# A change to a kernel

A Trainium2 kernel in Tile. Each change is traced through the code before it is run; then its result is given, and at the end why.

## The inputs

From the reference program:

~~~python
D_MODEL = 1024
BATCH = 1
SEQ = 512
DEPTH = 2
HEAD_DIM = 64
ATTN_GROUPS = ((128, 1), (512, 4), (2048, 16))
N_GROUPS = len(ATTN_GROUPS)
HEADS_PER_GROUP = 6
N_ATTN_HEADS = N_GROUPS * HEADS_PER_GROUP
ATTN_WIDTH = N_ATTN_HEADS * HEAD_DIM
ATTN_OUT_WIDTH = HEADS_PER_GROUP * HEAD_DIM
NUM_BUCKETS = 32
MAX_DISTANCE = 2048
RET_HEADS = 4
RET_QK_DIM = 256
RET_V_DIM = 2 * RET_QK_DIM
RET_QK_WIDTH = RET_HEADS * RET_QK_DIM
RET_V_WIDTH = RET_HEADS * RET_V_DIM
RET_CHUNK = 128
ROPE_BASE = 10000.0
D_FF = -(-8 * D_MODEL // (3 * 256)) * 256
ALPHA = (2 * DEPTH) ** 0.25
BETA = (8 * DEPTH) ** -0.25
LN_EPS = 1e-5
GN_EPS = 1e-5
SPLIT_SIZES = (ATTN_WIDTH, ATTN_WIDTH, ATTN_WIDTH,
               RET_QK_WIDTH, RET_QK_WIDTH, RET_V_WIDTH, RET_V_WIDTH,
               D_MODEL, D_MODEL)
IN_COLS = sum(SPLIT_SIZES)
SPLIT_POINTS = tuple(int(v) for v in np.cumsum(SPLIT_SIZES)[:-1])
kernel_name = "hybrid_dilated_attn_retention_deepnorm"
def setup_inputs(seed: int = 0) -> dict:
    key = jax.random.key(seed)
    ks = jax.random.split(key, 14)
    f32 = jnp.float32
    def nrm(k, shape, scale):
        return jax.random.normal(k, shape, f32) * scale
    return {
        "x": nrm(ks[0], (BATCH, SEQ, D_MODEL), 1.0),
        "rel_bias": nrm(ks[1], (NUM_BUCKETS, N_ATTN_HEADS), 0.2),
        "w_in": nrm(ks[2], (DEPTH, D_MODEL, IN_COLS), D_MODEL ** -0.5),
        "b_in": nrm(ks[3], (DEPTH, IN_COLS), 0.02),
        "w_attn_proj": nrm(ks[4], (DEPTH, ATTN_OUT_WIDTH, D_MODEL), BETA * ATTN_OUT_WIDTH ** -0.5),
        "w_ret_proj": nrm(ks[5], (DEPTH, RET_V_WIDTH, D_MODEL), BETA * RET_V_WIDTH ** -0.5),
        "w_out": nrm(ks[6], (DEPTH, D_MODEL, D_MODEL), BETA * D_MODEL ** -0.5),
        "ln1_g": 1.0 + nrm(ks[7], (DEPTH, D_MODEL), 0.02),
        "ln1_b": nrm(ks[8], (DEPTH, D_MODEL), 0.02),
        "w_ffn_gate": nrm(ks[9], (DEPTH, D_MODEL, D_FF), D_MODEL ** -0.5),
        "w_ffn_up": nrm(ks[10], (DEPTH, D_MODEL, D_FF), D_MODEL ** -0.5),
        "w_ffn_down": nrm(ks[11], (DEPTH, D_FF, D_MODEL), BETA * D_FF ** -0.5),
        "ln2_g": 1.0 + nrm(ks[12], (DEPTH, D_MODEL), 0.02),
        "ln2_b": nrm(ks[13], (DEPTH, D_MODEL), 0.02),
    }
def setup_inputs(seed=0):
    import zlib
    import numpy as np
    out = dict(_drawn_inputs(seed))
    spreads = {}
    factors = {'rel_bias': 8.0, 'b_in': 8.0}
    for name, (base, spread) in spreads.items():
        noise = np.random.default_rng([zlib.crc32(name.encode()), seed]).standard_normal(out[name].shape)
        drawn = base * np.exp(spread * noise) if base else spread * noise
        out[name] = __import__('jax').numpy.asarray(drawn.astype(out[name].dtype))
    for name, factor in factors.items():
        out[name] = (out[name] * factor).astype(out[name].dtype)
    return out
~~~

## The kernel

This version passes the check below. Parts that the changes do not touch are left out, as marked.

~~~python
import math
from collections import deque
from contextlib import ExitStack
import numpy as np
import concourse.bass as bass
import concourse.tile as tile
from concourse import mybir
from concourse._compat import with_exitstack
F32 = mybir.dt.float32
F32R = mybir.dt.float32r
I32 = mybir.dt.int32
AF = mybir.ActivationFunctionType
ALU = mybir.AluOpType
PSUM = bass.MemoryType.PSUM
DRAM = bass.MemoryType.DRAM
P = 128
S = 512
D = 1024
KD = D // P
NI = S // P
DEPTH = 2
HD = 64
HPG = 6
NG = 3
GW = HPG * HD
AW = NG * GW
NB = 32
MAXD = 2048
RH = 4
RQ = 256
RV = 512
FF = 2816
COLS = 11648
C_QA, C_KA, C_VA = 0, AW, 2 * AW
C_QR = 3 * AW
C_KR = C_QR + RH * RQ
C_VR = C_KR + RH * RQ
C_GR = C_VR + RH * RV
C_GA = C_GR + RH * RV
C_GB = C_GA + D
# ... lines 41 to 45 left out
BK = 32
FPARTS = ((0, 8), (8, 16), (16, 22))
HB = {"A11": 0, "A12": 1, "A22": 2, "S2": 3, "S3": 4, "S4": 5, "S1": 6}
@with_exitstack
def hybrid_kernel(ctx, tc, x, rel_bias, w_in, b_in, w_attn_proj, w_ret_proj, w_out,
                  ln1_g, ln1_b, w_ffn_gate, w_ffn_up, w_ffn_down, ln2_g, ln2_b,
                  c_cos, c_sin, c_dec, c_hot, c_id, out):
    nc = tc.nc
    pe, act, dve, pool = nc.tensor, nc.scalar, nc.vector, nc.gpsimd
    keep = ctx.enter_context(tc.tile_pool(name="keep", bufs=1))
    wp = ctx.enter_context(tc.tile_pool(name="wp", bufs=4))
    wk = ctx.enter_context(tc.tile_pool(name="wk", bufs=6))
    sm = ctx.enter_context(tc.tile_pool(name="sm", bufs=4, side="right"))
    rawp = ctx.enter_context(tc.tile_pool(name="rawp", bufs=8, side="right"))
    drp = ctx.enter_context(tc.tile_pool(name="drp", bufs=1, space=DRAM))
# ... lines 61 to 67 stand in the diff
    xl = keep.tile([P, KD, S], F32R, name="xl")
    xs = keep.tile([P, 4, 2, 4, 256], F32R, name="xs")
    dve.memset(mhalf, -0.5)
    def stage(name, bufs=1, side="left"):
        return tc.tile_pool(name=name, bufs=bufs, side=side, reuse_waits="tile")
    def mm(ps, a, b, start, stop):
        pe.matmul(ps, lhsT=a, rhs=b, start=start, stop=stop, skip_group_check=True)
    def mm3(ps, ah, al, bh, bl, start, stop):
        mm(ps, ah, bh, start, False)
        mm(ps, ah, bl, False, False)
        mm(ps, al, bh, False, stop)
    def psum(name="px"):
        return psm.tile([P, S], F32, tag="mm", name=name)
    def hilo(src, hi, lo):
        act.copy(out=hi, in_=src)
        dve.tensor_tensor(out=lo, in0=src, in1=hi.bitcast(F32), op=ALU.subtract)
    def raw(name="raw"):
        return rawp.tile([P, 1024], F32, tag="raw", name=name)
    def work(name):
        return wk.tile([P, S], F32, tag="w2", name=name)
    def rows(w):
        return w.rearrange("(k p) c -> p k c", p=P)
    def view(t, a, b):
        return t[:, :a * b].rearrange("p (a b) -> p a b", a=a)
    def load(src, a, b):
        v = view(raw(), a, b)
        for v_, s_ in pieces(v, src):
            nc.sync.dma_start(v_, s_)
        return v
# ... lines 97 to 101 left out
    def unit(v):
        a, b = v.shape[1], v.shape[2]
        h = view(wp.tile([P, 1024], F32R, tag="whi", name="whi"), a, b)
        l = view(wp.tile([P, 1024], F32R, tag="wlo", name="wlo"), a, b)
        hilo(v, h, l)
        return h, l
# ... lines 108 to 122 left out
        for _ in range(3):
# ... lines 124 to 127 left out
    side, rate, credit, awaited = deque(), [1.0], [0.0], [0] * NI
    def tick(us):
        if side:
            credit[0] += rate[0] * us
            while side and credit[0] >= 1.0:
                credit[0] -= 1.0
                side.popleft()()
    def pace(us):
        rate[0], credit[0] = len(side) / us, 0.0
    def drain():
        while side:
            side.popleft()()
    def nothing():
        pass
    def need(*tiles):
        while any(awaited[i] for i in tiles):
            side.popleft()()
    STEP = 0.68
    def to_xT(src, i, cp, late=None):
# ... lines 147 to 165 left out
        (a11, a12), (a21, a22) = cp
# ... lines 167 to 176 left out
        for hf in range(2):
# ... lines 178 to 187 left out
        out_ = [tuple(view(wp.tile([P, 1024], F32R, tag=t, name=t), 4, 256) for t in ("whi", "wlo")) for _ in vs]
        parts = [(hf, slice(q * P, (q + 1) * P), cc) for q, cc in enumerate((c, c2)) for hf in range(2)]
        for hf, cs, cc in parts:
# ... lines 191 to 197 left out
        cs = slice(q * P, (q + 1) * P)
# ... lines 199 to 201 left out
        ps = psum("ps")
# ... lines 203 to 208 left out
        pss = [psum("ps") for _ in tiles]
# ... lines 210 to 218 left out
    def xstat(units, n, st, evict, token_outer=False, toks=range(NI)):
        ks = [(u, kk) for u in units for kk in range(u[0].shape[1])]
# ... lines 221 to 234 left out
    def tail_units(raws):
        out_ = []
        for j, r in enumerate(raws):
            v = xs[:, j].rearrange("p h k t -> p h (k t)").rearrange("p h (a b) -> p h a b", a=2)
            hilo(r, v[:, 0], v[:, 1])
            out_.append((v[:, 0], v[:, 1]))
        return out_
    ORDER = ((1, "A11", "B11"), (2, "A12", "B21"), (5, "S1", "P1"), (3, "S4", "B22"),
             (6, "S2", "P2"), (7, "S3", "P3"), (4, "A22", "P4"))
    CHAIN = {1: "A", 6: "A", 7: "A", 4: "A", 2: "X", 5: "C", 3: "C"}
    FIRST = (1, 2, 5)
    WIDE = tuple(ORDER[i] for i in (0, 2, 4, 1, 5, 3, 6))
    WIDE1 = tuple(ORDER[i] for i in (0, 1, 2, 4, 3, 5, 6))
    class Right:
        def __init__(self, src, shapes, order=ORDER, loads=("B11", "B21", "P1", "P3", "B22"), adds=True):
            self.src, self.shapes, self.order, self.loads, self.adds, self.t = src, shapes, order, loads, adds, {}
        def load(self, *names):
            for n in names:
                if (n, 0) in self.t:
                    continue
                for u, (a, b) in enumerate(self.shapes):
                    r = self.t[n, u] = load(self.src({"P1": "B11", "P3": "B12"}.get(n, n), u), a, b)
                    if n in ("P1", "P3"):
                        pool.dma_start(r, self.src({"P1": "B12", "P3": "B22"}[n], u), accum_op=ALU.add)
# ... lines 259 to 262 left out
                h = view(wp.tile([P, 1024], F32R, tag="whi", name="whi"), a, b)
# ... lines 264 to 282 left out
                    dve.tensor_tensor(out=r, in0=r, in1=self.t["B22" if n == "P2" else "B21", u], op=ALU.add)
# ... lines 284 to 291 left out
    def pair_right(w1, w2, c, order=WIDE):
        def src(b, u):
            k = 4 if b[1] == "2" else 0
            return (w2 if b[2] == "2" else w1)[:, k:k + 4, c:c + 256]
        return Right(src, [(4, 256)], order, ("B11", "P1", "B22", "P3", "B21"))
    def x_left(an, j, ts_):
# ... lines 298 to 304 left out
    def tall(right, n, left, ev, bias_=None):
        ps = {}
        for (i, an, bn), units in zip(ORDER, right.operands()):
            ks = [(u, k) for u in units for k in range(u[0].shape[1])]
            c = CHAIN[i]
            for a in range(2):
# ... lines 311 to 317 left out
                ts_ = slice(a * P, (a + 1) * P)
                for j, ((h, l), k) in enumerate(ks):
                    p_ = ps[c, a]
                    ah, al = left(an, j, ts_)
# ... lines 322 to 330 left out
    def wide(right, left, ev):
        ps = {}
        for (i, an, bn), ((h, l),) in zip(right.order, right.operands()):
            c = CHAIN[i]
            if i in FIRST:
                ps[c] = psum("ps")
            for q in range(2):
                cs = slice(q * P, (q + 1) * P)
                for k in range(4):
                    ah, al = left(an, k, slice(0, 256))
                    mm3(ps[c][:, q * 256:(q + 1) * 256], h[:, k, cs], l[:, k, cs], ah, al,
                        i in FIRST and q == 0 and k == 0, k == 3)
                    tick(STEP / 2)
            ev(i, ps[c])
    def run(g):
        for _ in g:
            pass
    def halves(w, k0, nk, c1, c2, n):
        def src(b, u):
            k = k0 + (sum(nk) if b[1] == "2" else 0) + sum(nk[:u])
            c = c1 if b[2] == "1" else c2
            return w[:, k:k + nk[u], c:c + n]
# ... lines 353 to 370 stand in the diff
            e = slice(BK, 2 * BK)
            dve.tensor_tensor(out=bh[e], in0=r[e], in1=bh[e].bitcast(F32), op=ALU.subtract)
        return make
    def biased(right, n, row, left, right_done):
        sn = {}
        def ev(i, a, ps):
            if i in (1, 5, 6):
                sn[i, a] = work("sn")[:, :n]
                act.copy(out=sn[i, a], in_=ps)
            elif i == 2:
                left(a, ps, sn[1, a])
            elif i == 3:
                dve.tensor_tensor(out=sn[6, a], in0=ps, in1=sn[6, a], op=ALU.subtract)
                right_done(a, sn[6, a])
            elif i == 7:
                dve.tensor_tensor(out=sn[5, a], in0=sn[5, a], in1=ps, op=ALU.subtract)
                right_done(2 + a, sn[5, a])
            elif i == 4:
                left(2 + a, ps, None)
        return tall(right, n, x_left, ev, row)
    bias_d = drp.tile([HPG, L0 + 2 * L1], F32, name="bias_d")
# ... lines 392 to 398 stand in the diff
        dve.memset(tab[NB:NB + 1], NEG)
        pool.dma_start(tab[:NB], rel_bias)
        parts = ((0, 0, L0), (1, L0, L1), (2, L0 + L1, L1))
        for g, o, n in parts:
            pool.dma_start(hots[g][:NB + 1, :n], c_hot[:, o:o + n])
        def one(g, o, n):
            hot = hots[g]
            px = psum()
            mm(px[:HPG, :n], tab[:, g * HPG:(g + 1) * HPG], hot[:NB + 1, :n], True, True)
            bv = work("bv")
            dve.tensor_copy(bv[:HPG, :n], px[:HPG, :n])
            pool.dma_start(bias_d[:, o:o + n], bv[:HPG, :n])
        ops = [lambda a=a: one(*a) for a in parts]
# ... lines 412 to 417 left out
    def attention_pair(hp, qk, v, yp, bias, yaT):
# ... lines 419 to 443 left out
        def turn(i):
            pxs, ss, j0 = wrk[i]
            for od in range(2):
                j1 = j0 if od == 0 else 0
                px = pxs[od].rearrange("p (h c) -> p h c", h=2)
                for hh in range(2):
                    for j in range(j1, 2):
                        pe.transpose(px[:, hh, j * P:(j + 1) * P], ss[od][:, hh, j * P:(j + 1) * P], ident)
                act.copy(out=ss[od][:, :, j1 * P:], in_=px[:, :, j1 * P:])
            latest["sT"] = ss[1]
        def values(i):
            pxs, sTs, j0 = wrk.pop(i)
            px = pxs[0]
            for od in range(2):
                j1 = j0 if od == 0 else 0
                vs = (v[i - 1][:, 0] if i else None, v[i][:, 0]) if od == 0 else (v[i][:, 1], v[i][:, 2])
                for j in range(j1, 2):
                    for hh in range(2):
                        cs = slice(hh * HD, (hh + 1) * HD)
# ... lines 463 to 500 left out
        def turn_weights(od):
            px = weights[od] = psum()
            for i in range(NI):
                pe.transpose(px[:, i * P:(i + 1) * P], wide_[od][:, i * P:(i + 1) * P], ident)
        def combine(od):
# ... lines 506 to 508 left out
            else:
                dve.tensor_tensor(out=yo, in0=yo, in1=weights[od], op=ALU.mult)
                yr = yaT[:, hp].rearrange("p (l r) -> p r l", r=4)
# ... lines 512 to 521 left out
    VB = 288
    NQ = AW // P
    bTs, bQs = [], []
    for ly in range(DEPTH):
        bQs.append(sm.tile([P, NQ], F32, tag="bQ", name="bQ", bufs=2))
        bTs.append(sm.tile([P, COLS // P], F32, tag="bT", name="bT", bufs=2))
    def bias_cols(ly, braw):
        n = COLS // P
        px = psum()
        pe.transpose(px[:, :n], braw, ident[:n, :n])
        dve.tensor_copy(bTs[ly], px[:, :n])
        act.mul(out=bQs[ly], in_=px[:, C_QA // P:C_QA // P + NQ], mul=HD ** -0.5)
    def layer(ly, cp):
        w_l = rows(w_in[ly])
        b_l = b_in[ly]
        bT = bTs[ly]
        def bcol(c):
# ... lines 539 to 545 stand in the diff
        cos = csp.tile([P, S], F32, name="cos")
        sin = csp.tile([P, S], F32, name="sin")
        def slot(name="op", dt=F32R):
            return opp.tile([P, 2, S], dt, tag="op", name=name)
        def turned(t, ts_, hi, lo):
            n = t.shape[2]
            s = view(work("rs"), 2, n)
            cs, sn_ = (a[:, ts_].unsqueeze(1).to_broadcast([P, 2, n]) for a in (cos, sin))
            dve.tensor_tensor(out=s, in0=t, in1=sn_, op=ALU.mult)
            dve.tensor_tensor(out=t, in0=t, in1=cs, op=ALU.mult)
            dve.tensor_tensor(out=t[:, 0], in0=t[:, 0], in1=s[:, 1], op=ALU.subtract)
            dve.tensor_tensor(out=t[:, 1], in0=t[:, 1], in1=s[:, 0], op=ALU.add)
            hilo(t, hi[:, :, ts_], lo[:, :, ts_])
        def rotary(h):
            cq, ck = C_QR + h * RQ, C_KR + h * RQ
            for n_ in "qk":
# ... lines 562 to 568 left out
            def ev(i, ps):
                p2 = ps.rearrange("p (q t) -> p q t", q=2)
# ... lines 571 to 586 left out
        def ret_values_gates(h):
# ... lines 588 to 591 left out
            def left(i, ps, s):
                if s is not None:
                    dve.tensor_tensor(out=s, in0=ps, in1=s, op=ALU.add)
                vr[i] = slot("vr")
                hilo(ps if s is None else s, vr[i][:, 0], vr[i][:, 1])
# ... lines 597 to 599 left out
        with stage("attn") as ap_, stage("attw", 4) as aw:
# ... lines 601 to 622 left out
                def put(v, j, half):
                    for e, (hp, g) in enumerate(pairs):
                        bs = (bQs[ly], bT)[j]
                        c = (0, C_KA // P)[j] + (g * GW + hp * P) // P
                        o_, i_ = qk[hp, g][:, j], v[:, e]
                        if g:
                            o_ = o_.rearrange("p (r l) -> p r l", r=4)[:, :, half * 64:half * 64 + 64]
                            i_ = i_.rearrange("p (l r) -> p r l", r=4)
                        else:
                            o_ = o_[:, half * 256:half * 256 + 256]
                        act.activation(out=o_, in_=i_, func=AF.Identity, bias=bs[:, c:c + 1], scale=(HD ** -0.5, 1.0)[j])
# ... lines 634 to 650 left out
            if ly == 0:
# ... lines 652 to 661 left out
                parts = [[tuple(view(wp.tile([P, 1024], F32R, tag=t, name=t), 4, 256) for t in ("whi", "wlo"))
                          for hf in range(2)] for g in range(2)]
# ... lines 664 to 678 left out
                vecs = bias_vectors([aw.tile([P, S], F32, tag="bias", name="hot") for _ in range(NG)])
# ... lines 680 to 683 left out
                pss = [psum("ps") for _ in tiles]
# ... lines 685 to 692 left out
                def copies():
                    for f in late:
                        f()
                    late.clear()
# ... lines 697 to 714 left out
                drain()
# ... lines 716 to 722 left out
            if ly:
                pss = wstat_halves([(us, j) for us in us0 for j in range(2)])
                drain()
# ... lines 726 to 731 left out
            for t in range(2):
                c1, c2 = C_VA + t * VB, C_VA + (2 + t) * VB
                def put(i, s, c):
                    nc.sync.dma_start(v_d[i * P:(i + 1) * P, c - C_VA:c - C_VA + VB], s)
                def left(i, ps, s, c1=c1):
                    if s is None:
                        s = work("sn")[:, :VB]
                        act.copy(out=s, in_=ps)
                    else:
                        dve.tensor_tensor(out=s, in0=ps, in1=s, op=ALU.add)
                    put(i, s, c1)
                run(biased(halves(w_l, 0, (2, 2), c1, c2, VB), VB, va_row(ly, t),
                           left, lambda i, s, c2=c2: put(i, s, c2)))
            drain()
# ... lines 746 to 748 left out
                    b = aw.tile([P, 2, 2 * P], F32, tag="bias", name="bias")
# ... lines 750 to 766 left out
            bias, tail = {}, []
            load_bias(0)
            for hp in range(HPG // 2):
# ... lines 770 to 776 left out
                if hp == 1:
                    us = qk_units(2, 2)
                    qk_slot(2, 2)
                    qk_put(2, 2, 0, wstat(us, 0))
                drain()
                ops, t_ = attention_pair(hp, [qk[hp, g] for g in range(NG)], load_v(hp), outputs_last if hp == HPG // 2 - 1 else outputs_, bias, yaT)
# ... lines 783 to 787 left out
                for at, f in zip((31, 30, 28, 22, 20, 18, 13, 12, 3), reversed(tail)):
                    ops.insert(at, f)
                side.extend([nothing] * (3, 3, 8)[hp] + ops)
                tail = t_
                pace(25 if hp < 2 else 32)
            n = [nothing]
            side.extend(n * 3 + tail[:1] + n * 8 + tail[1:3] + n * 2 + tail[3:4] + n * 2 + tail[4:5] + n + tail[5:6])
            pace(42)
            rotary(0)
            vg = ret_values_gates(0)
# ... lines 798 to 804 stand in the diff
                heads[h]["p"] = [rp.tile([P, 2, S - j * P], F32R, tag=f"p{j}", name="pj") for j in range(NI)]
                def one(j):
                    n = S - j * P
                    ps = psum()[:, :n]
                    for d in range(2):
                        (kh, kl), (qh, ql) = ([t_[:, d] for t_ in heads[h][n_]] for n_ in "kq")
                        ks = slice(j * P, (j + 1) * P)
                        mm3(ps, kh[:, ks], kl[:, ks], qh[:, j * P:], ql[:, j * P:], d == 0, d == 1)
                    t = work("pt")
                    dve.tensor_tensor(out=t[:, :n], in0=ps, in1=dec[:, :n], op=ALU.mult)
                    sl = heads[h]["p"][j]
                    hilo(t[:, :n], sl[:, 0], sl[:, 1])
                return [lambda j=j: one(j) for j in range(NI)]
            def ret_outputs(h):
                ys = {}
                mv = sm.tile([P, NI, 2], F32, tag="mv4", name="mv", bufs=2)
                def one(i):
# ... lines 822 to 829 left out
                    y = ys[i] = rp.tile([P, RV], F32, tag="yb", name="yb", bufs=4)
# ... lines 831 to 835 left out
                def turn(i):
                    px = psum()
                    for t in range(NI):
                        pe.transpose(px[:, t * P:(t + 1) * P], ys[i][:, t * P:(t + 1) * P], ident)
                    o_ = work("yt")
                    act.copy(out=o_, in_=px)
                    act.dma_start(y_d[h * RV:(h + 1) * RV, i * P:(i + 1) * P].rearrange("(t p) s -> p t s", p=P),
                                  o_.rearrange("p (t s) -> p t s", t=NI))
# ... lines 844 to 848 left out
            for h in range(RH):
                if h:
                    side.extend(ops)
                    pace(18)
                    rotary(h)
                    drain()
                    vg = ret_values_gates(h)
                    side.extend(turns)
                ops = ret_scores(h)
                if h:
                    side.extend([nothing] + ops)
                else:
                    side.extend([nothing] + ops + tail[6:7] + [nothing] * 2 + tail[7:8] + [nothing] + tail[8:] + [nothing])
                pace(15 if h == 0 else 32)
                run(vg)
                drain()
                ops, turns = ret_outputs(h)
# ... lines 866 to 939 stand in the diff
            lnp[:] = [t[:, n * D:(n + 1) * D] for n in range(2)]
# ... lines 941 to 947 stand in the diff
            rs = rstd_of(mv[:, 1:2])
            dve.scalar_tensor_tensor(out=xi, in0=xi, scalar=mv[:, 0:1], in1=g_, op0=ALU.subtract, op1=ALU.mult)
            n = D if dst is None else D // 2
            for c in range(0, D, n):
                o_ = xi[:, c:c + n]
                dve.scalar_tensor_tensor(out=o_, in0=o_, scalar=rs, in1=b_[:, c:c + n], op0=ALU.mult, op1=ALU.add)
# ... lines 954 to 1010 stand in the diff
        cp = []
        def h_put(o_, v, c, step):
            e = c + step * (v.shape[1] - 1) + 1
            hilo(v, o_[:, c:e:step, 0], o_[:, c:e:step, 1])
        def h_sums(o_, a11, a12, a21, a22):
            h_put(o_, a22.unsqueeze(1), HB["A22"], 1)
            dve.tensor_tensor(out=a22, in0=a21, in1=a22, op=ALU.subtract)
            dve.tensor_tensor(out=a21, in0=a11, in1=a21, op=ALU.subtract)
            dve.tensor_tensor(out=a11, in0=a22, in1=a11, op=ALU.subtract)
            dve.tensor_tensor(out=a12, in0=a11, in1=a12, op=ALU.add)
        def ffn_plain(f, o_):
            ug, uu = pair_units(wg_l, f * P), pair_units(wu_l, f * P)
            pgs = wstat_halves([(u, e) for u in (ug, uu) for e in range(2)])
            drain()
            side.extend(x_sums(xc))
            pace(8)
            ts = []
# ... lines 1028 to 1037 left out
        def ffn_pair(f, o_, sums):
            sn = {}
            def ev(i, ps):
                p2 = ps.rearrange("p (q t) -> p q t", q=2)
# ... lines 1042 to 1055 left out
                elif i == 4:
                    v, v0 = sn[5], sn[6]
                    dve.tensor_tensor(out=v, in0=v, in1=p2, op=ALU.mult)
                    if sums:
                        h_sums(o_, v0[:, 0], v0[:, 1], v[:, 0], v[:, 1])
                        h_put(o_, v, HB["S3"], 2)
                        h_put(o_, v0, HB["S2"], 2)
                    else:
                        h_put(o_, v, 2, 1)
            wide(pair_right(wu_l, wg_l, f * P, WIDE1 if f == 2 else WIDE), x_left, ev)
        def down_blocks(f0, f1, ht, first):
            nk = (2,) * ((f1 - f0) // 4)
            def src(b, u):
                k = f0 + (b[1] == "2") + 4 * u
                c = (b[2] == "2") * 512
                return wd_l[:, k:k + 3:2, c:c + 512]
            def left(an, j, ts_):
# ... lines 1073 to 1079 stand in the diff
                    dve.tensor_tensor(out=o_, in0=o_, in1=v, op=op)
            def ev(i, a, ps):
                v = ps
                if i in (5, 6, 7):
                    v = work("sn")
                    act.copy(out=v, in_=ps)
                if i in (1, 2):
                    add(a, 0, v, i == 1)
                elif i == 4:
                    add(2 + a, 0, v, True)
                elif i == 5:
                    add(2 + a, 1, v, True)
                elif i == 7:
                    add(2 + a, 1, v, False, ALU.subtract)
                elif i == 6:
# ... lines 1095 to 1098 left out
        for part, (f0, f1) in enumerate(FPARTS):
            last = part == len(FPARTS) - 1
            ht = []
            for f in range(f0, f1, 2):
                ht.append(fo.tile([P, 7, 2, 256], F32R, tag="op", name="ht"))
# ... lines 1104 to 1107 left out
                if f == 2:
                    drain()
            rate[0], credit[0] = 0.5 / STEP, 0.0
            if not last:
                down_blocks(f0, f1, ht, part == 0)
                continue
            lt = fo.tile([P, 2 * D], F32, tag="op", name="lnp")
            ln_par(lt, ln2_g[ly], ln2_b[ly])
            def h_tok(k, i):
                t, q = ht[k // 2], 2 * (i // 2) + k % 2
                cs = slice(i % 2 * P, (i % 2 + 1) * P)
                return t[:, q, 0, cs], t[:, q, 1, cs]
            def evd(hf, i, ps):
                residual(i, hf, ps, False, True)
# ... lines 1122 to 1129 stand in the diff
                cp.extend(x_copies())
            ends = ((0, (2, 3)), (1, (2,)), (1, (3,))) if not final else ((0, (2,)), (1, (2,)), (0, (3,)), (1, (3,)))
            for hf, toks in ((0, (0, 1)), (1, (0,)), (1, (1,))) + ends:
                xstat(units[hf], 512, h_tok, lambda i, ps, hf=hf: evd(hf, i, ps), toks=toks)
        fin.close()
        return cp
    xcopy = None
    for ly in range(DEPTH):
        xcopy = layer(ly, xcopy)
def _bucket(dist):
# ... lines 1140 to 1142 left out
def _constants():
# ... lines 1144 to 1160 left out
    b2 = np.where((rel1 >= 0) & (rel1 % 4 == 0), bk, NB)
# ... lines 1162 to 1168 left out
def kernel(**inputs):
# ... lines 1170 to 1180 left out
    for name, a in arrays.items():
        args.append(nc.dram_tensor(name, a.shape, mybir.dt.from_np(a.dtype), kind="ExternalInput").ap())
    args.append(nc.dram_tensor("out", (S, D), F32, kind="ExternalOutput").ap())
# ... lines 1184 to 1187 left out
~~~

## The check

Each version is built for the chip and then run in the instruction-level simulator with its race detector on. The run must end, and the outputs must be finite and agree with the reference within bounds. A version can fail by a data race, a semaphore race, a deadlock, NaN or inf, wrong values, a read of memory that it has not written, or a refusal by the build. The simulator fills memory that was never written with NaN and refuses most reads of bytes that still belong to an earlier tile. Tile gives a tile its slot at its first write; tiles of one tag take their slots in the order in which the code first writes them, while other ready work may be reordered; a deadlock over slots is found when the kernel is built. The race detector takes semaphore waits and drains, with what follows from them, as order. Queue order serves between TensorE's matmuls and transposes, except in the row-tile case below; on another engine it does not order a compute instruction's write after an earlier compute instruction's read, whatever the distance. It also counts as data races, when nothing orders them, two engines on one PSUM bank and 32-partition quadrant, reads included; two matmuls from different row tiles of one tiling mode into one bank and quadrant; and two Pool instructions in which different Q7 cores both read or both write the same 16 partitions, the cores being counted from each operand's start partition. A wait on an engine's compute instruction covers its earlier compute instructions. Most reads of SBUF or PSUM bytes last written under another tensor's name are refused, padding included.

## Change 1, to the kernel above

~~~diff
--- before.py
+++ after.py
@@ -61,7 +61,7 @@
     psm = ctx.enter_context(tc.tile_pool(name="psm", bufs=8, space=PSUM))
     ident = keep.tile([P, P], F32, name="ident")
     mhalf = keep.tile([P, 1], F32, name="mhalf")
-    NR = DEPTH * (RH + 2)
+    NR = DEPTH * (RH + 4)
     pick = keep.tile([P, NR], F32R, name="pick")
     bh = keep.tile([P, 1024], F32R, name="bh")
     xh = keep.tile([P, KD, S], F32R, name="xh")
@@ -353,18 +353,23 @@
         return Right(src, [(k, n) for k in nk])
     def va_row(ly, t):
         return DEPTH * RH + 2 * ly + t
+    def gate_row(ly, t):
+        return DEPTH * (RH + 2) + 2 * ly + t
     def bias_rows():
         r = raw("rb")
         pool.memset(r, 0.0)
-        for q in (0, BK):
-            for ly in range(DEPTH):
-                for b2 in range(2):
-                    o, e = b2 * RV, (C_VR, C_GR)[b2]
-                    pool.dma_start(r[q + ly * RH:q + (ly + 1) * RH, o:o + RV],
-                                   b_in[ly, e:e + RH * RV].rearrange("(h n) -> h n", h=RH))
-                    e = C_VA + 2 * b2 * VB
-                    pool.dma_start(r[q + va_row(ly, 0):q + va_row(ly, 2), o:o + VB],
-                                   b_in[ly, e:e + 2 * VB].rearrange("(h n) -> h n", h=2))
+        for ly in range(DEPTH):
+            for b2 in range(2):
+                o, e = b2 * RV, (C_VR, C_GR)[b2]
+                pool.dma_start(r[ly * RH:(ly + 1) * RH, o:o + RV],
+                               b_in[ly, e:e + RH * RV].rearrange("(h n) -> h n", h=RH))
+                e = C_VA + 2 * b2 * VB
+                pool.dma_start(r[va_row(ly, 0):va_row(ly, 2), o:o + VB],
+                               b_in[ly, e:e + 2 * VB].rearrange("(h n) -> h n", h=2))
+                e = (C_GA, C_GB)[b2]
+                pool.dma_start(r[gate_row(ly, 0):gate_row(ly, 2), o:o + S],
+                               b_in[ly, e:e + D].rearrange("(h n) -> h n", h=2))
+        pool.dma_start(r[BK:BK + NR], r[:NR])
         def make():
             dve.tensor_tensor(out=r[:, RV:], in0=r[:, RV:], in1=r[:, :RV], op=ALU.add)
             act.copy(out=bh, in_=r)
@@ -392,7 +397,7 @@
     bias_r = drp.tile([P, HPG * (L0 + 2 * L1)], F32, name="bias_r")
     v_d = drp.tile([S, AW], F32, name="v_d")
     y_d = drp.tile([RH * NI * P, S], F32, name="y_d")
-    g_d = drp.tile([2, KD * P, S], F32, name="g_d")
+    g_d = drp.tile([S, D], F32, name="g_d")
     spill = drp.tile([S, D], F32, name="spill")
     def bias_vectors(hots):
         tab = sm.tile([NB + 1, NG * HPG], F32, tag="tab", name="tab", bufs=1)
@@ -539,7 +544,8 @@
             return bT[:, c // P:c // P + 1]
         heads = [{} for _ in range(RH)]
         lay = ExitStack()
-        yap = lay.enter_context(stage("yap", side="right"))
+        yas, ret = ExitStack(), ExitStack()
+        yap = yas.enter_context(stage("yap", side="right"))
         yaT = yap.tile([P, NG, S], F32, name="yaT")
         opp = lay.enter_context(stage("opp", 9))
         csp = yap
@@ -798,7 +804,8 @@
             for _ in range(4):
                 next(vg)
             drain()
-        with stage("ret") as rp:
+        with ret:
+            rp = ret.enter_context(stage("ret"))
             def ret_scores(h):
                 dec = rp.tile([P, S], F32, tag="dec", name="dec")
                 pool.dma_start(dec, c_dec[h])
@@ -866,74 +873,227 @@
             side.extend(ops + turns)
             wa_l, wr_l = rows(w_attn_proj[ly]), rows(w_ret_proj[ly])
             y_v = rows(y_d)
-            ylow = xs.rearrange("p s h k t -> p (s h k t)").rearrange("p (h k t) -> p h k t", h=2, k=KD)
-            yraw = {}
-            def y_load(q):
-                yraw[q] = load(y_v[:, 2 * q:2 * q + 2], 2, S)
-            def y_parts(k):
-                return (ylow[:, 0, k], ylow[:, 1, k]) if k < KD else (xh[:, k - KD], xl[:, k - KD])
-            def y_put(q):
-                if q < 4:
-                    hilo(yraw[q], ylow[:, 0, 2 * q:2 * q + 2], ylow[:, 1, 2 * q:2 * q + 2])
-                else:
-                    ks = slice(2 * q - KD, 2 * q - KD + 2)
-                    hilo(yraw[q], xh[:, ks], xl[:, ks])
-            def gates(dp, sa, sb):
-                sn = {}
-                def put(o_, v, c, ts_):
-                    for q in range(2):
-                        act.activation(out=o_[:, q, ts_], in_=v[:, q], func=AF.Sigmoid, bias=bcol(c + (2 * dp + q) * P))
-                def ev(i, ps):
-                    p2 = ps.rearrange("p (q t) -> p q t", q=2)
-                    if i in (1, 5, 6):
-                        sn[i] = work("sn").rearrange("p (q t) -> p q t", q=2)
-                        act.copy(out=sn[i], in_=p2)
-                    elif i == 2:
-                        dve.tensor_tensor(out=sn[1], in0=p2, in1=sn[1], op=ALU.add)
-                        put(sa, sn[1], C_GA, slice(0, 256))
-                    elif i == 3:
-                        dve.tensor_tensor(out=sn[6], in0=p2, in1=sn[6], op=ALU.subtract)
-                        put(sb, sn[6], C_GB, slice(0, 256))
-                    elif i == 7:
-                        dve.tensor_tensor(out=sn[5], in0=sn[5], in1=p2, op=ALU.subtract)
-                        put(sb, sn[5], C_GB, slice(256, 512))
-                    elif i == 4:
-                        put(sa, p2, C_GA, slice(256, 512))
-                wide(pair_right(w_l[:, :, C_GA:], w_l[:, :, C_GB:], dp * 256), x_left, ev)
-                act.dma_start(g_d[1, dp * 256:(dp + 1) * 256].rearrange("(e p) s -> p e s", p=P), sb)
-            pace(40)
-            sgs, ya = [], []
+            sga, ya, yb = [None] * NI, [], [[None, None], [None, None]]
+            sbp, sbs, yrs = [rp], [], ExitStack()
             def ya_put(t):
                 ya.append(slot("ya"))
                 hilo(yaT[:, t], ya[t][:, 0], ya[t][:, 1])
-            for dp in range(KD // 2):
-                if dp == KD // 2 - 1:
+            def y_part(a, b, u):
+                k = 8 * b + 4 * u
+                return y_v[:, k:k + 4, a * 256:a * 256 + 256]
+            def y_blocks():
+                yas.close()
+                ret.close()
+                sbp[0] = lay.enter_context(stage("sbp"))
+                yr = yrs.enter_context(stage("yr", side="right"))
+                for a, b in ((0, 0), (1, 0), (1, 1), (0, 1)):
+                    yb[a][b] = [yr.tile([P, 4, 256], F32, name=f"yr{a}{b}") for _ in range(2)]
+                    for u in range(2):
+                        nc.sync.dma_start(yb[a][b][u], y_part(a, b, u))
+            def y_put(o, u, r):
+                ks, ts_ = slice(4 * u, 4 * u + 4), slice(o, o + 256)
+                hilo(r, xh[:, ks, ts_], xl[:, ks, ts_])
+            def gates(c):
+                cs = slice(c * S, (c + 1) * S)
+                def left(i, ps, s):
+                    if s is not None:
+                        dve.tensor_tensor(out=s, in0=ps, in1=s, op=ALU.add)
+                    if sga[i] is None:
+                        sga[i] = slot("sg", F32)
+                    act.activation(out=sga[i][:, c], in_=ps if s is None else s, func=AF.Sigmoid)
+                def right(i, t):
+                    sb = sbp[0].tile([P, S], F32, tag="sb", name="sb", bufs=2)
+                    sbs.append(sb)
+                    act.activation(out=sb, in_=t, func=AF.Sigmoid)
+                    act.dma_start(g_d[i * P:(i + 1) * P, cs], sb)
+                return biased(halves(w_l, 0, (2, 2), C_GA + c * S, C_GB + c * S, S), S, gate_row(ly, c), left, right)
+            pace(40)
+            run(gates(0))
+            for n_, _ in enumerate(gates(1)):
+                if n_ == 2:
                     drain()
-                    side.extend([nothing] * 4 + [lambda t=t: ya_put(t) for t in range(NG)] + [lambda q=q: y_load(q) for q in range(2)])
-                    pace(18)
-                sgs.append(slot("sg", F32))
-                gates(dp, sgs[dp], rp.tile([P, 2, S], F32, tag="sb", name="sb"))
+                    side.extend([nothing] + [lambda t=t: ya_put(t) for t in range(NG)] + [y_blocks])
+                    pace(9)
             drain()
-            was = [unit(load(wa_l[:, :, :256], NG, 256))]
-            for dp in range(KD // 2):
-                h, l = was[dp]
-                y_put(dp)
-                if dp < 2:
-                    y_load(dp + 2)
-                if dp + 1 < KD // 2:
-                    was.append(unit(load(wa_l[:, :, (dp + 1) * 256:(dp + 2) * 256], NG, 256)))
-                for e in range(2):
-                    cs = slice(e * P, (e + 1) * P)
+            late = sbs[-3]
+            act.copy(out=xh[:, 0:8:4, 0:1], in_=late[:, 0:2].unsqueeze(2))
+            act.copy(out=xh[:, 0, 256:257], in_=late[:, 0:1])
+            one = sm.tile([P, 1], F32, tag="one", name="one", bufs=1)
+            dve.tensor_scalar(one, late[:, 0:1], 0.0, 1.0, op0=ALU.mult, op1=ALU.add)
+            def block_w(b, u):
+                k = 8 * (b[1] == "2") + 2 * u
+                c = (b[2] == "2") * S
+                return wr_l[:, k:k + 2, c:c + S]
+            was = [[unit(load(wa_l[:, o:o + n, hf * S:(hf + 1) * S], n, S)) for o, n in ((0, 2), (2, 1))] for hf in range(2)]
+            pch = [load(block_w("B11", u), 2, S) for u in range(4)]
+            b21 = [load(block_w("B21", u), 2, S) for u in range(4)]
+            (a11, a12), (a21, a22) = yb
+            s2 = []
+            def add(r, b, u):
+                pool.dma_start(r, block_w(b, u), accum_op=ALU.add)
+            def s1(u):
+                dve.scalar_tensor_tensor(out=a22[u], in0=a21[u], scalar=one, in1=a22[u], op0=ALU.mult, op1=ALU.subtract)
+                hilo(a22[u], xs[:, u, 0], xs[:, u, 1])
+            def s3_raw(u):
+                dve.tensor_tensor(out=a21[u], in0=a11[u], in1=a21[u], op=ALU.subtract)
+            def s2_raw(u):
+                dve.tensor_tensor(out=a22[u], in0=a22[u], in1=a11[u], op=ALU.subtract)
+            def s2_put(u):
+                for q in range(2):
+                    t = slot("s2")
+                    s2.append(t)
+                    h, l = (t[:, e].rearrange("p (k t) -> p k t", k=2) for e in range(2))
+                    hilo(a22[u][:, 2 * q:2 * q + 2], h, l)
+                pool.dma_start(a22[u], y_part(0, 1, u), accum_op=ALU.add)
+            def s3_put(u):
+                y_put(0, u, a21[u])
+                nc.sync.dma_start(a21[u], y_part(1, 1, u))
+            def s4_put(u):
+                hilo(a22[u], xs[:, 2 + u, 0], xs[:, 2 + u, 1])
+            def y_left(an, j, ts_):
+                if an in ("S1", "S4"):
+                    t = xs[:, 2 * (an == "S4") + j // 4]
+                    return t[:, 0, j % 4, ts_], t[:, 1, j % 4, ts_]
+                if an == "S2":
+                    o = j % 2 * 256 + ts_.start
+                    return s2[j // 2][:, 0, o:o + P], s2[j // 2][:, 1, o:o + P]
+                o = 256 * (an[1] == "2" or an == "A12") + ts_.start
+                return xh[:, j, o:o + P], xl[:, j, o:o + P]
+            for u in range(2):
+                y_put(0, u, a11[u])
+            for u in range(2):
+                y_put(256, u, a12[u])
+            more = [lambda f=f, u=u: f(u) for f in (s1, s3_raw, s2_raw, s2_put) for u in range(2)]
+            more += [nothing] * 2 + [lambda f=f, u=u: f(u) for f in (s3_put, s4_put) for u in range(2)]
+            more += [lambda u=u: y_put(256, u, a21[u]) for u in range(2)]
+            wo_l = rows(w_out[ly])
+            b22, wo, stream = [], [], []
+            def emit(n):
+                g, u = divmod(n, 4)
+                if g in (0, 2, 4, 6):
+                    stream.append(unit(pch[u]))
+                    if g < 6:
+                        add(pch[u], ("B12", "B22", "B21")[g // 2], u)
+                elif g == 1:
+                    stream.append(unit(b21[u]))
+                    b22.append(load(block_w("B22", u), 2, S))
+                elif g in (3, 5):
+                    stream.append(unit(b22[u]))
+                    if g == 3:
+                        add(b22[u], "B12", u)
+                else:
+                    stream.append(unit(wo[u]))
+                if g in (5, 6):
+                    wo.append(load(wo_l[:, 2 * u:2 * u + 2, (g - 5) * S:(g - 4) * S], 2, S))
+            for hf in range(2):
+                for i in range(NI):
                     ps = psum("ps")
-                    for t in range(NG):
-                        mm3(ps, h[:, t, cs], l[:, t, cs], ya[t][:, 0], ya[t][:, 1], t == 0, t == NG - 1)
-                    v = sgs[dp][:, e]
+                    ks = [(u, k) for u in was[hf] for k in range(u[0].shape[1])]
+                    for t, ((h, l), k) in enumerate(ks):
+                        yh, yl = (ya[t][:, e, i * P:(i + 1) * P] for e in range(2))
+                        mm(ps, yh, h[:, k], t == 0, False)
+                        mm(ps, yh, l[:, k], False, False)
+                        mm(ps, yl, h[:, k], False, t == NG - 1)
+                    v = sga[i][:, hf]
                     dve.tensor_tensor(out=v, in0=v, in1=ps, op=ALU.mult)
-                pool.dma_start(g_d[0, dp * 256:(dp + 1) * 256].rearrange("(e p) s -> p e s", p=P), sgs[dp])
+                    if hf * NI + i >= 2:
+                        more.pop(0)()
+                    if hf * NI + i in (5, 7):
+                        emit(len(stream))
+            m, mps = [], ExitStack()
+            turns = [0] * NI
+            rate[0], credit[0] = 0.5 / STEP, 0.0
+            gv = {}
+            def g_load(hf, pair, ts):
+                for i, t in zip(pair, ts):
+                    gv[i, hf] = t
+                    nc.sync.dma_start(t, g_d[i * P:(i + 1) * P, hf * S:(hf + 1) * S])
+            def g_slot():
+                t = slot("gb", F32)
+                return [t[:, q] for q in range(2)]
+            def g_small():
+                return [sbp[0].tile([P, S], F32, tag="sb", name="gb", bufs=2) for _ in range(2)]
+            def gated(i, hf, v, o_=None):
+                g, ga = gv[i, hf], sga[i][:, hf]
+                if o_ is None:
+                    o_ = ga
+                dve.tensor_tensor(out=g, in0=g, in1=v, op=ALU.mult)
+                dve.tensor_tensor(out=o_, in0=ga, in1=g, op=ALU.add)
+                turns[i] += 1
+                def turn():
+                    turns[i] -= 1
+                    px = psum()
+                    for d in range(4):
+                        pe.transpose(px[:, d * P:(d + 1) * P], o_[:, d * P:(d + 1) * P], ident)
+                    ts_ = slice(i * P, (i + 1) * P)
+                    hilo(px.rearrange("p (d t) -> p d t", d=4), m[hf][:, 0, :, ts_], m[hf][:, 1, :, ts_])
+                side.extend([nothing] * (1 if i % 2 else 4) + [turn])
+            def copies(pss):
+                ts = [work("sn") for _ in pss]
+                for t, ps in zip(ts, pss):
+                    act.copy(out=t, in_=ps)
+                return ts
+            pss, sn = {}, {}
+            for n in range(28):
+                g, u = divmod(n, 4)
+                i, an, _ = ORDER[g]
+                c = CHAIN[i]
+                emit(n + 2)
+                if more:
+                    more.pop(0)()
+                if n == 10:
+                    assert not more
+                    yrs.close()
+                    mp = mps.enter_context(stage("mp", side="right"))
+                    m.extend(mp.tile([P, 2, 4, S], F32R, name=f"m{hf}") for hf in range(2))
+                if n == 4:
+                    g_load(0, (0, 1), g_slot())
+                elif n == 6:
+                    g_load(1, (0, 1), g_small())
+                elif n == 16:
+                    g_load(1, (2, 3), g_slot())
+                elif n == 21:
+                    g_load(0, (2, 3), g_small())
+                if u == 0 and i in FIRST:
+                    pss[c] = [psum("ps") for _ in range(2)]
+                h, l = stream[n]
+                for k in range(2):
+                    for a in range(2):
+                        ah, al = y_left(an, 2 * u + k, slice(a * P, (a + 1) * P))
+                        p_ = pss[c][a]
+                        mm(p_, ah, h[:, k], i in FIRST and u == 0 and k == 0, False)
+                        mm(p_, ah, l[:, k], False, False)
+                        mm(p_, al, h[:, k], False, u == 3 and k == 1)
+                        tick(STEP)
+                if u < 3:
+                    continue
+                if i in (1, 5, 6):
+                    sn[i] = copies(pss[c])
+                for a in range(2):
+                    if i == 2:
+                        dve.tensor_tensor(out=sn[1][a], in0=pss[c][a], in1=sn[1][a], op=ALU.add)
+                        gated(a, 0, sn[1][a])
+                    elif i == 6:
+                        dve.tensor_tensor(out=sn[6][a], in0=pss["C"][a], in1=sn[6][a], op=ALU.subtract)
+                        gated(a, 1, sn[6][a])
+                    elif i == 7:
+                        dve.tensor_tensor(out=sn[5][a], in0=sn[5][a], in1=pss[c][a], op=ALU.subtract)
+                        gated(2 + a, 1, sn[5][a])
+                    elif i == 4:
+                        if a == 0:
+                            drain()
+                        gated(2 + a, 0, pss[c][a], work("sn"))
+            emit(30)
+            emit(31)
         lay.close()
         fin = ExitStack()
-        fp = fin.enter_context(stage("fin", side="right"))
-        xt = fp.tile([P, NI, D], F32, name="xtok")
+        fp = fin.enter_context(stage("fin"))
+        xt = [fp.tile([P, 2, D], F32, name="xtok") for _ in range(2)]
+        res = (x if ly == 0 else spill).rearrange("(h i p) d -> h p i d", p=P, h=2)
+        for t, src in zip(xt, res):
+            pool.dma_start(t, src)
+        def xtok(i):
+            return xt[i // 2][:, i % 2]
         lnp = []
         stats = [sm.tile([P, 2, 6], F32, tag=f"stats{i}", name="stats", bufs=1) for i in range(NI)]
         def ln_par(t, gsrc, bsrc):
@@ -941,7 +1101,7 @@
             for o_, src in zip(lnp, (gsrc, bsrc)):
                 pool.dma_start(o_, src.partition_broadcast(P))
         def norm(i, dst=None):
-            xi = xt[:, i]
+            xi = xtok(i)
             g_, b_ = lnp
             mv = sm.tile([P, 2], F32, tag="mv", name="mv")
             dve.bn_aggr(out=mv, in_=stats[i])
@@ -954,57 +1114,29 @@
                 if dst is not None:
                     nc.sync.dma_start(dst[:, c:c + n], o_)
         def residual(i, hf, ps, first, last):
-            o_ = xt[:, i, hf * 512:(hf + 1) * 512]
+            o_ = xtok(i)[:, hf * 512:(hf + 1) * 512]
             if first:
                 dve.scalar_tensor_tensor(out=o_, in0=o_, scalar=ALPHA, in1=ps, op0=ALU.mult, op1=ALU.add)
             else:
                 dve.tensor_tensor(out=o_, in0=o_, in1=ps, op=ALU.add)
             if last:
                 dve.bn_stats(out=stats[i][:, hf], in_=o_)
-        with stage("mp") as mp:
-            m = mp.tile([P, 2, KD, S], F32R, name="m")
-            xc = [[mp.tile([P, 4, 256], F32, name=f"xc{a}{b}") for b in range(2)] for a in range(2)]
-            res = x if ly == 0 else spill
-            pool.dma_start(xt, res.rearrange("(i p) d -> p i d", p=P))
-            ln_par(mp.tile([P, 2 * D], F32, name="lnp"), ln1_g[ly], ln1_b[ly])
-            def wr_unit(dp, h):
-                return unit(load(wr_l[:, 4 * h:4 * h + 4, dp * 256:(dp + 1) * 256], 4, 256))
-            for dp in range(KD // 2):
-                us = [wr_unit(dp, h) for h in range(2)]
-                if dp == 0:
-                    for q in range(4, 8):
-                        y_load(q)
-                    for q in range(4, 8):
-                        y_put(q)
-                us += [wr_unit(dp, h) for h in range(2, RH)]
-                va, vb = (load(rows(g_d[b, dp * 256:(dp + 1) * 256]), 2, S) for b in range(2))
-                pss = [psum("ps") for _ in range(2)]
-                for hh, (h, l) in enumerate(us):
-                    for e in range(2):
-                        cs = slice(e * P, (e + 1) * P)
-                        for t in range(4):
-                            k = 4 * hh + t
-                            yh, yl = y_parts(k)
-                            mm3(pss[e], h[:, t, cs], l[:, t, cs], yh, yl, k == 0, k == 4 * RH - 1)
-                            tick(STEP)
-                for e in range(2):
-                    d = 2 * dp + e
-                    sa, sb = va[:, e], vb[:, e]
-                    dve.tensor_tensor(out=sb, in0=sb, in1=pss[e], op=ALU.mult)
-                    dve.tensor_tensor(out=sa, in0=sa, in1=sb, op=ALU.add)
-                    hilo(sa, m[:, 0, d], m[:, 1, d])
-            wo_l = rows(w_out[ly])
+        with stage("lp") as lp:
+            xc = [[lp.tile([P, 4, 256], F32, name=f"xc{a}{b}") for b in range(2)] for a in range(2)]
+            ln_par(lp.tile([P, 2 * D], F32, name="lnp"), ln1_g[ly], ln1_b[ly])
             def m_tok(k, i):
-                return m[:, 0, k, i * P:(i + 1) * P], m[:, 1, k, i * P:(i + 1) * P]
-            rate[0], credit[0] = 0.5 / STEP, 0.0
-            for hf in range(2):
-                def evo(i, ps, hf=hf):
-                    residual(i, hf, ps, True, True)
-                    if hf == 1:
-                        norm(i)
-                        side.extend([nothing] * (6, 2, 4, 5)[i] + to_xT(xt[:, i], i, xc))
-                raws = [load(wo_l[:, k:k + 2, hf * 512:(hf + 1) * 512], 2, 512) for k in range(0, KD, 2)]
-                xstat([unit(r) for r in raws] if hf == 0 else tail_units(raws), 512, m_tok, evo, token_outer=(hf == 1))
+                return (m[k // 4][:, e, k % 4, i * P:(i + 1) * P] for e in range(2))
+            def evo(hf, i, ps):
+                residual(i, hf, ps, True, True)
+                if hf == 1:
+                    norm(i)
+                    side.extend([nothing] * (6, 2, 5, 4)[i] + to_xT(xtok(i), i, xc))
+            units = [stream[28:], tail_units(wo[4:])]
+            for hf, toks in ((0, (0, 1)), (1, (0,)), (1, (1,)), (0, (2, 3)), (1, (2,)), (1, (3,))):
+                while any(turns[i] for i in toks):
+                    side.popleft()()
+                xstat(units[hf], S, m_tok, lambda i, ps, hf=hf: evo(hf, i, ps), toks=toks)
+        mps.close()
         fo = fin.enter_context(stage("fo", 4))
         wg_l, wu_l, wd_l = rows(w_ffn_gate[ly]), rows(w_ffn_up[ly]), rows(w_ffn_down[ly])
         final = ly == DEPTH - 1
@@ -1073,7 +1205,7 @@
                 t = ht[j][:, HB[an], :, ts_]
                 return t[:, 0], t[:, 1]
             def add(i, hf, v, fresh, op=ALU.add):
-                o_ = xt[:, i, hf * 512:(hf + 1) * 512]
+                o_ = xtok(i)[:, hf * 512:(hf + 1) * 512]
                 if first and fresh:
                     dve.scalar_tensor_tensor(out=o_, in0=o_, scalar=ALPHA, in1=v, op0=ALU.mult, op1=op)
                 else:
@@ -1122,8 +1254,8 @@
                 if hf == 1:
                     norm(i, out[i * P:(i + 1) * P] if final else None)
                     if not final:
-                        pool.dma_start(spill[i * P:(i + 1) * P], xt[:, i])
-                        side.extend([nothing] * (6, 2, 6, 3)[i] + to_xT(xt[:, i], i, cp))
+                        pool.dma_start(spill[i * P:(i + 1) * P], xtok(i))
+                        side.extend([nothing] * (6, 2, 6, 3)[i] + to_xT(xtok(i), i, cp))
             raws = [[load(wd_l[:, a:a + 2, hf * 512:(hf + 1) * 512], 2, 512) for a in range(f0, f1, 2)] for hf in range(2)]
             units = [[unit(r) for r in raws[0]], tail_units(raws[1])]
             if not final:
~~~

### Trace

1. The hunks, in order.
- `NR` goes from 12 to 16: `pick` is `[P, 16]`.
- `gate_row` and `bias_rows`: gate biases go into rows 12 to 15 of `r`; one SBUF-to-SBUF DMA copies rows 0..15 to 32..47.
- `g_d` becomes `[S, D]`, token-major, holding gate B only.
- `yap` moves to stack `yas`, `ret` becomes an ExitStack.
- Main hunk: gates through `biased`; `y_blocks` closes `yas` and `ret`, opens `sbp` and `yr`; seven block products for `w_ret_proj`; tags `raw` (8), `whi`/`wlo` (4), `op` (9), `w2` (6), `mm` (8), `sb` (2); `xh`, `xl`, `xs` reused; `fin` moves left, `xt` becomes two tiles.
- Later hunks: `xtok(i)` replaces `xt[:, i]`; pool `lp` replaces `mp`; new `xstat` order.

2. Bias rows. `gate_row` = 12 + 2·ly + t gives 12..15, below `BK` = 32. The copy reads `r[:16]`, all 1024 columns, written by `pool.memset` and the DMAs under the name `rb`; Tile waits on them. `make` turns the right half into left plus right, as for the other rows. The lines of `tall` that apply the row, and the fill of `pick`, are left out. `C_GB + D` = 11648 = `COLS`, in bounds.

3. Is `sbs[-3]` a live tile? `right` runs four times per `gates` call, so `sbs` has 8 entries and `late` is entry 5, written at `i == 3, a == 1` of `gates(1)`. Entries 6 and 7 come at `i == 7`. `late` is read after the loop. If entries 5, 6, 7 all lie in `sbp` with `bufs=2`, entry 7 needs a slot: entry 5 is held, entry 6 frees after its `act.dma_start`, so entry 7 takes that. If entry 5 lies in `rp`, `ret.close()` precedes its read in code. This turns on the yield count of `tall`, which is left out. With `pace(9)`, five items give 0.556 per µs, and `y_blocks` fires 9 µs after `n_ == 2`, about 13 ticks. A product is 2×4 ticks of 0.68, 5.4 µs. With one yield per product, `n_ == 2` follows product 5; product 3 takes 5.4 µs, so its evictions precede `y_blocks`, which fires inside product 6. Entry 5 then is an `rp` tile read after its pool closed.

4. Does that break anything? The stage is built with `reuse_waits="tile"`, and a tile's release depends on all its accessors. What the builder does with a read traced after the close is not printed. `sbp` opens over the same side, and entry 6 or 7 could take those bytes. With two yields per product, `n_ == 2` falls at product 2, a = 0, and `y_blocks` fires 9 µs later, about the end of product 5 or start of product 3, so entries 4 to 7 lie in `sbp`. Entries 4, 5 fill two slots, 6 takes 4's, and 7 takes 6's after its DMA, or must take 5's if slots rotate strictly; then `sbs[-3]` would block. The passing `for _ in range(4): next(vg)` fits either count. The printed lines do not settle this.

5. Open the algebra. `s1`: a22 := a21·1 − a22, so S1 = A21 − A22. `s3_raw`: a21 := A11 − A21 = S3. `s2_raw`: a22 := S1 − A11 = S2. `s2_put` accumulates `y_part(0, 1)`: S4 = S2 + A12. On the right: `pch` = B11, then +B12 (P1), +B22 (P2), +B21; `b22` = B22, then +B12 (P3 at g = 5).
Chain A: M1 = A11·B11. C11 = M1 + A12·B21. Correct.
C12 = C − A after product 6, C = S1·P1 + S4·B22, A = M1 + S2·P2.
Coefficient of A21: (B11+B12) + B22 − (B11+B12+B22) = 0. A11: −B22 − B11 + B11+B12+B22 = B12. A12: B22. The A22 term: −(B11+B12) − B22 + P2 = 0. But that should follow the sign of A21 reversed, and it does. Correct.
C22 = sn[5] − A after product 7 = S1·P1 − M1 − S2·P2 − S3·(B12+B22). A21: B11+B12 − P2 + B12+B22 = B12. A22: −B11−B12 + P2 = B22. A11: −B11 + P2 − B12−B22 = 0. Correct.
C21 = A after product 4 = M1 + S2·P2 + S3·P3 + A22·(P2+B21). A11: B11 − P2 + P3 = 0. A21: P2 − P3 = B11. A22: −P2 + P2 + B21 = B21. Correct.

6. Timing of `more` against its readers. It has 16 items; six pop in the `was` loop (s1, s3_raw, s2_raw), then n = 0, 1 `s2_put`; 2, 3 nothing; 4, 5 `s3_put`; 6, 7 `s4_put`; 8, 9 `y_put(256)`. Empty at n = 10. A11 at `xh[..., 0:256]` is read for n = 0..3 and overwritten by S3 from n = 4. A12 at 256.. is read for n = 4..7; A22 overwrites it at n = 8, 9. `y_left`: "S3"[1] is "3", offset 0; "A22" and "A12" give 256; "A11" gives 0. S4 is written by n = 7, read at n = 12. Each value is in place when read.

7. `emit`. `emit(0)`, `emit(1)` come in the `was` loop, n + 2 covers 2..29, then 30, 31. g = 7 uses `wo[0..3]` (half 0, loaded at g = 5); `tail_units(wo[4:])` gives half 1. Tag `raw`: `pch` and `b21` take 8 once the `was` raws free; each `b22[u]` follows the unit of `b21[u]`; `wo[u]` follows the last unit of `b22[u]` or `pch[u]`. The peak is 8 of 8. Tag `whi`: `was` holds 4; `emit(0)` comes after half 0 freed two, and the loop holds n, n+1, n+2.

8. Tag `op`, 9 slots. `sga` 4 + `ya` 3 = 7; `ya` frees; `s2` 4 makes 8; `gb` at n = 4 makes 9, freed at n = 7; `gb` at n = 16 makes 9 again. It fits exactly. Tag `sb`: `late` frees before `g_small` at n = 6; that pair frees at n = 19, before n = 21.

9. Tag `w2`, 6 slots: sn[1] n = 3..7, sn[5] n = 11..23, sn[6] at 19: peak 4; two more at n = 27 once sn[5] is done. PSUM: three chains of two banks plus `px`, within 8; X frees at n = 7. `gated` reads one PSUM input; transposes read SBUF. `m` exists from n = 10; the first `turn` is queued at n = 7 behind four `nothing`. Rate 0.5 per tick, 4 ticks per n: n = 8, 9 pop the four, `turn` pops at n = 10, after `m.extend`. It closes within that one trip.

10. `g_d` blocks (0,0) to (3,1) are all stored before `g_load`. The stray writes of F32 `late` into F32R `xh` match what `hilo` does with `act.copy`, and `y_put` overwrites them. `m` covers the tokens of each group of `toks` after the `turns` loop ahead of it. The SBUF total cannot be formed from the printed lines.

11. Weighing. Algebra, indices and slot counts close, several with no margin. No fault is certain. The riskiest access is the read of `late = sbs[-3]`; its lifetime rests on the unprinted yields of `tall`, and the release after all accessors under `reuse_waits="tile"` and `bufs=2` is what closes it. A slot deadlock or stale read there ranks first among possible faults, lack of space second. The forecast is a pass.

Verdict before the run: it passes the check (chance of passing: 62 in 100).

### Result

The version deadlocked.

~~~text
DeadlockException: Deadlock detected!
Tile xtok_6769 (needed by I-6771, InstDMACopy from kernel.py::1094) is waiting for a slot of tag 'xtok' (without tag= or offset=, a tile's tag is its name) of pool 'fin' (bufs=1); all of that tag's slots are held by xtok_6768.
Tile whi_7395 (needed by I-7397, InstTensorCopy from kernel.py::265) is waiting for a slot of tag 'whi' (without tag= or offset=, a tile's tag is its name) of pool 'wp' (bufs=4); all of that tag's slots are held by whi_7114, whi_7118, whi_7126, whi_7130.
Tile raw_7641 (needed by I-7642, InstDMACopy from kernel.py::95) is waiting for a slot of tag 'raw' (without tag= or offset=, a tile's tag is its name) of pool 'rawp' (bufs=8); all of that tag's slots are held by raw_7383, raw_7385, raw_7388, raw_7390, raw_7393, raw_7634, raw_7636, raw_7639.
If the tiles on a line above must be live at the same time, raise bufs= for their tag or give some of them another tag.
  line 1316, in kernel: with tile.TileContext(nc) as tc:
~~~

## Trying a fix

The first line says that `xtok_6769` waits for the only slot of tag `xtok` in `fin`, held by `xtok_6768`. `xt = [fp.tile([P, 2, D], F32, name="xtok") for _ in range(2)]` makes two tiles of one name, hence one tag, with `bufs=1`. The first is used until the layer's final `norm`, whose FFN input needs all tokens, including those in the second; neither can move. The `whi_7395` and `raw_7641` lines are likely FFN weights queued behind this. A repair must give each half its own slot; separate names do so without doubling any other tag of `fin`. The `yr{a}{b}` comprehension makes the same slip: `yb[a][b]` holds two blocks under one tag. It is not in the message, but is mended too.

~~~diff
--- before.py
+++ after.py
@@ -888,5 +888,5 @@
                 yr = yrs.enter_context(stage("yr", side="right"))
                 for a, b in ((0, 0), (1, 0), (1, 1), (0, 1)):
-                    yb[a][b] = [yr.tile([P, 4, 256], F32, name=f"yr{a}{b}") for _ in range(2)]
+                    yb[a][b] = [yr.tile([P, 4, 256], F32, name=f"yr{a}{b}{u}") for u in range(2)]
                     for u in range(2):
                         nc.sync.dma_start(yb[a][b][u], y_part(a, b, u))
@@ -1089,5 +1089,5 @@
         fin = ExitStack()
         fp = fin.enter_context(stage("fin"))
-        xt = [fp.tile([P, 2, D], F32, name="xtok") for _ in range(2)]
+        xt = [fp.tile([P, 2, D], F32, name=f"xtok{h}") for h in range(2)]
         res = (x if ly == 0 else spill).rearrange("(h i p) d -> h p i d", p=P, h=2)
         for t, src in zip(xt, res):
~~~

Both halves of `xt` now have slots, 16 KiB together as before the change. `yr` grows from 16 to 32 KiB, the size of the two `m` tiles that later follow it beside `opp` and `sbp`: 36 + 4 + 32 = 72 KiB. The earlier `fin` plus `mp` also took 72 KiB, so space should hold. The deadlock may have hidden a race or another slot fault around `late`, `yr` or the new output order, but a pass is more likely. Chance of passing: 77 in 100.

The patched version passed the check.

The pass confirms that one slot for the two halves was the fault, though the version was not run on a chip. The patch cures it, adds no order and takes back nothing of the change; its `yr` hunk takes 16 KiB more per partition while that pool is open. The `yr` hunk was not tested alone, so neither its need nor its harm is proven. "A repair must give each half its own slot" is too strong: one `[P, NI, D]` tile would also do. The reading of the `whi` and `raw` lines guesses at left-out lines.

## Why change 1 failed

The deciding rule is in the message itself: without `tag=` or `offset=`, a tile's tag is its name, and `stage` gives each tag `bufs=1` by default. Before the change the residual was one tile, `[P, NI, D]`, so one slot sufficed. Since both halves are live together, no order of the instructions fits them into one slot, and the fault is real.

On a chip. The build stops while the instructions are being ordered, so no program exists and nothing reaches a chip.

The trace in hindsight. Step 1 noted "`xt` becomes two tiles" but left `xtok` out of its list of tags, and no later step visited pool `fin`. Steps 7 to 9 counted `raw`, `whi`, `op`, `sb`, `w2` and PSUM, and step 11 concluded that "slot counts close". That was false, as no step had counted the slots of `fin`. Its "No fault is certain" was false for the same reason: the printed default of `stage`, the constant name in the comprehension, and `xtok(i)` used for all four token tiles up to `evd` settle this one.

Pool `yr` was skipped likewise, with each pair of blocks in one slot. The message does not name those tags, and whether they fail alone was not run.

The code around the risk ranked first, `late = sbs[-3]`, is unchanged in the patched version, which passes. Step 3 was false where it let product 3's evictions precede `y_blocks`. In `biased` the branch `i == 3` reads `sn[6, a]`, which only the branch `i == 6` sets, so entry 5 cannot be written before product 6 is done for `a == 1`. On the step's own count `y_blocks` fires inside product 6, so entry 5 would lie in `sbp`, not in `rp`. The lines of `tall` that place these evictions and the yields are left out. The algebra of step 5 and the pop counts of steps 6 and 9 recount correctly.

To carry over. When a change splits one tile into several or creates tiles in a comprehension, find the tag of each (its name if neither `tag=` nor `offset=` is given) and the `bufs` that hold for it, the tile's own or else the pool's, and count how many must be live together. Do this for every new pool, not only for the rotating tags.
